# A change to a kernel

A Trainium2 kernel in raw Bass for eight cores. Each change is traced through the code before it is run; then its result is given, and at the end why.

## The inputs

From the reference program:

~~~python
D_MODEL = 1024
BATCH = 1
SEQ = 1024
DEPTH = 2
N_MIXERS = 4
HEAD_DIM = 64
N_HEADS = D_MODEL // HEAD_DIM
D_FF = 4 * D_MODEL
Q_BLOCK = 128
ROPE_THETA = 500000.0
ROT_DIM = HEAD_DIM // 4
RMS_EPS = 1e-6
NEG_INF = -1e30
FORCE_SCORE = 1e9
POOL_WINDOWS = (2, 4, 8, 16)
POOL_GROUP = D_MODEL // len(POOL_WINDOWS)
CONV_WIDTH = 3
NSA_KV_HEADS = 4
NSA_GROUP = N_HEADS // NSA_KV_HEADS
CMP_BLOCK = 32
CMP_STRIDE = 16
SLC_BLOCK = 64
SLC_TOPK = 16
WIN = 512
CMP_HIDDEN = 256
kernel_name = "hybrid_fox_pool_conv_nsa_trunk"
~~~

The reference program's inputs, by name, type and shape, before any split over the cores:

~~~text
x: float32 [1, 1024, 1024]
positions: int32 [1024]
l0_norm_mix: float32 [1024]
l0_fox_w_qkv: float32 [1024, 3072]
l0_fox_w_f: float32 [1024, 16]
l0_fox_b_f: float32 [16]
l0_fox_w_o: float32 [1024, 1024]
l0_norm_mlp: float32 [1024]
l0_mlp_w1: float32 [1024, 4096]
l0_mlp_w2: float32 [4096, 1024]
l1_norm_mix: float32 [1024]
l1_pool_w: float32 [4, 256, 256]
l1_pool_scale: float32 [1024]
l1_norm_mlp: float32 [1024]
l1_mlp_w1: float32 [1024, 4096]
l1_mlp_w2: float32 [4096, 1024]
l2_norm_mix: float32 [1024]
l2_conv_w_in: float32 [1024, 3072]
l2_conv_w: float32 [3, 1024]
l2_conv_w_out: float32 [1024, 1024]
l2_norm_mlp: float32 [1024]
l2_mlp_w1: float32 [1024, 4096]
l2_mlp_w2: float32 [4096, 1024]
l3_norm_mix: float32 [1024]
l3_nsa_w_in: float32 [1024, 2608]
l3_nsa_cmp_pe_k: float32 [32, 64]
l3_nsa_cmp_w1_k: float32 [2048, 256]
l3_nsa_cmp_w2_k: float32 [256, 64]
l3_nsa_cmp_pe_v: float32 [32, 64]
l3_nsa_cmp_w1_v: float32 [2048, 256]
l3_nsa_cmp_w2_v: float32 [256, 64]
l3_nsa_w_o: float32 [1024, 1024]
l3_norm_mlp: float32 [1024]
l3_mlp_w1: float32 [1024, 4096]
l3_mlp_w2: float32 [4096, 1024]
final_norm: float32 [1024]
~~~

## The kernel

This version passes the check below. Parts that the changes do not touch are left out, as marked.

~~~python
from contextlib import ExitStack
import itertools
import numpy as np
import concourse.bass as bass
from concourse import mybir
F32 = mybir.dt.float32
F32R = mybir.dt.float32r
ACT = mybir.ActivationFunctionType
ALU = mybir.AluOpType
CORES = 8
T = 1024
D = 1024
P = 128
KD = D // P
HEADS = 16
HD = 64
PAIRS = HEADS // 2
FF = 4096
NF = FF // P
WINDOWS = (2, 4, 8, 16)
HALO = max(WINDOWS)
OWN = T // CORES
QN = OWN + HALO
Q2 = 2 * QN
FIRST_Q = T - QN
NT = T // P
HALF = 512
V_WIDTHS = (384, 384, 256)
V_FIRST = (0, 3, 6)
V_BEHIND = 2
VG = V_WIDTHS[0] + HEADS
V0_ORDER = (4, 5, 6, 7, 0, 1, 2, 3)
X_PIECES = [(0, HALF, HALF + 2 * P), (0, HALF + 2 * P, T), (0, 0, HALF), (1, HALF, T), (1, 0, HALF)]
X_PIECES += [(k, 0, T) for k in range(2, KD)]
FIRST_PIECES = 3
X_LANDED = [sum(b - a for k2, a, b in X_PIECES[:n] if k2 == k) for n, (k, _, _) in enumerate(X_PIECES)]
SCALE = HD ** -0.5
EPS = 1e-6
NEG = -1e30
KB = 1024
ARENA = 206 * KB
RING_A, RING_B = 5, 16
SQ_BUFS = 3
STAT_BEHIND = 0
SPLIT_AHEAD = 14
STAT_AT = 14
O_EARLY = 2
O_AHEAD = 5
O_LAST = 4
GROUP = HALF // P
STACK = (slice(0, HALO), slice(32, 32 + HALO), slice(64, 64 + HALO))
STACKED = STACK[2].stop
GROUPS = NF // GROUP
FIRST_GROUPS = 3
KPAIRS = KD // 2
POOL_AT = 6
POOL_EARLY = 1
POOL_BEFORE_STAT = 2
WINDOWS_AHEAD = 4
IDLE_FIRST, IDLE_POOL = 3, 1
FIRST_LIMIT = 8
FIRST_AHEAD = 2
UP1_AHEAD = 15
TAIL_AHEAD = 8
# ... lines 65 to 85 left out
UNITS = unit_order()
U = {name: n for n, name in enumerate(UNITS)}
FIRST_B = U["o", 0]
PLAIN = ("o", "up0", "dn0")
SPLITS = list(itertools.accumulate(int(name[0] not in PLAIN) for name in UNITS))
UP1_ORDER = [name for name in UNITS if name[0] == "up1"]
def build(nc, weights, w_vg, x_t, x_own, b_f, gains, pool_scale, key_cols, mask, tri_in, ident_in, band_in, band_halo_in,
          gain_out, out):
    ctx = ExitStack()
    with ctx:
        def sem(name):
            return ctx.enter_context(nc.semaphore(name))
        base = (nc.sbuf_base + 31) // 32 * 32
        ctx.enter_context(nc.sbuf_tensor("arena", [P, ARENA // 4], F32))
        def at(name, shape, dt, off):
            return nc.alloc_sbuf_tensor_at(name, shape, dt, offset=base + off)
        ident = at("ident", [P, P], F32, 0)
        ones = at("ones", [P, P], F32, 1024)
# ... lines 104 to 116 left out
        GT = NT * HEADS
# ... lines 118 to 121 left out
        XG = 16 * KB
        xg = at("x_gain_parts", [P, 2 * KD * T], F32R, XG)
        VK = 80 * KB
        v_sb = [at(f"values{g}", [P, NT * n], F32, VK + off) for g, (n, off) in enumerate(zip(V_WIDTHS, (0, 20 * KB, 0)))]
        k_sb = at("keys", [P, T], F32, VK + 16 * KB)
        sq_x = [at(f"x_squares{i}", [P, T], F32, VK + 16 * KB + 4 * KB * i) for i in range(SQ_BUFS)]
        sq_sum = at("x_squares_sum", [P, T], F32, VK + 28 * KB)
        RA = 112 * KB
        LP = 144 * KB
# ... lines 131 to 136 left out
        OT = 180 * KB
        o_sb = at("attn_out", [P, PAIRS * QN], F32, OT)
        HT = 189 * KB
        q_sb = [at(f"queries{i}", [P, QN], F32, HT + 576 * i) for i in range(2)]
        SC = HT + 4608
        sum_tmp = [at(f"sum_tmp{i}", [P, NT * Q2 // 2], F32, off) for i, off in enumerate((SC, OT + 4608))]
        max_all = at("max_all", [P, Q2], F32, SC + 4608)
        rstd_row = at("rstd_row", [P, QN], F32, SC + 5760)
        row_inv = at("row_inv", [P, QN], F32, SC + 7488)
        q_half = at("q_half", [P, QN], F32, SC + 8640)
        diag = at("rstd_diagonals", [P, 2 * P], F32, SC)
# ... lines 148 to 169 left out
        def ring_slot(n, off):
            return (at(f"w_raw{n}", [P, 1024], F32, off), at(f"w_lo{n}", [P, 1024], F32R, off),
                    at(f"w_hi{n}", [P, 1024], F32R, off + 4 * KB))
        A_PLACES = [RA + 8 * KB * i for i in range(4)] + [LP + 27648]
# ... lines 174 to 176 left out
        def place_a(u):
            return (u + 2) % RING_A
# ... lines 179 to 184 left out
        def slot_of(u):
            if u < 2:
                return slot_first[u]
            return ring_a[place_a(u)] if u < FIRST_B else ring_b[(u - FIRST_B) % RING_B]
        ps = ctx.enter_context(nc.psum_tensor("acc", [P, 8 * HALF], F32))
        def bank(b, n=HALF):
            return ps[:, b * HALF:b * HALF + n]
# ... lines 192 to 205 left out
        diag_done, row_full, row_done = sem("diag_done"), sem("row_full"), sem("row_done")
        gate_step, gate_act = sem("gate_step"), sem("gate_act")
        col_full, ncol_done = sem("col_full"), sem("ncol_done")
        proj_full = sem("proj_full")
        v_done = sem("v_done")
        scale_done, k_done = sem("scale_done"), sem("k_done")
        q_half_done, q_step = sem("q_half_done"), sem("q_step")
        s_full, s_used, idle_ready = sem("s_full"), sem("s_used"), sem("idle_ready")
        max_step, max_done, sub_done, exp_done = sem("max_step"), sem("max_done"), sem("sub_done"), sem("exp_done")
        sum_step, sum_full, inv_done = sem("sum_step"), sem("sum_full"), sem("inv_done")
        pv_full, o_done = sem("pv_full"), sem("o_done")
# ... lines 217 to 231 left out
        y_out = [sem(f"y_out{i}") for i in range(2)]
        block = ctx.enter_context(nc.Block())
        proj = [("v", 0, t) for t in V0_ORDER] + [("k", 0, 0), ("q", 0), ("k", 0, 1)]
        for p in range(PAIRS - 1):
            proj += [("k", p + 1, 0), ("q", p + 1), ("k", p + 1, 1)]
            if p == V_BEHIND:
                proj += [("v", 1, t) for t in range(NT)]
        proj += [("v", 2, t) for t in range(NT)]
        PROJ = {name: n for n, name in enumerate(proj)}
        K1_BANK, COL_BANK = 7, 6
        LATER_V_BANKS = (4, 5, 0, 1, 2, 3, 4, 5)
        V_PAIR = {1: V_BEHIND, 2: PAIRS - 1}
        proj_banks = list(V0_ORDER)
        for name in proj[NT:]:
            if name[0] == "k" and name[2]:
                proj_banks.append(K1_BANK)
            elif name[0] == "v":
                proj_banks.append(LATER_V_BANKS[name[2]])
            else:
                proj_banks.append(9 - next(b for b in reversed(proj_banks) if b in (4, 5)))
        def proj_bank(n):
            return proj_banks[n]
        PV_BANKS = [6] * (PAIRS - 1) + [4]
        SUM_BANKS = [proj_bank(PROJ["q", p + 2]) for p in range(PAIRS - 2)] + [6, 5]
        def score_psum(t, half):
            return bank(t // 2 % 2 * 2 + half)[:, t % 2 * QN:(t % 2 + 1) * QN]
        def sum_psum(p):
            return bank(SUM_BANKS[p])[:, Q2:Q2 + QN]
        O_BANKS, DN0_BANKS = tuple(range(KD)), (6, 7)
        O_STAT_BANK, DN0_STAT_BANKS, POOL_STAT_BANK = 7, (4, 5), 5
        def z_psum(g):
            return bank(g)[:, 0:2 * P], bank(g)[0:HALO, 2 * P:4 * P]
        def pooled_psum(j):
            return bank(4 + j % 4, P)
        BAND_HALVES = [slice(i * 2 * OWN, (i + 1) * 2 * OWN) for i in range(2)]
        SS = VG + 16
        def xr_cols(j, first=0):
            return slice(j * QN + first, (j + 1) * QN)
        def tokens3(a, n, j0, j1, c0, c1):
            return a[:, :].rearrange("p (k n) -> p k n", n=n)[:, j0:j1, c0:c1]
        def up_banks(i):
            v = ps[:, 2 * (i % 3) * HALF:(2 * (i % 3) + 2) * HALF].rearrange("p (b n) -> p b n", n=HALF)
            return v[:, :, 0:QN]
# ... lines 275 to 309 left out
        LIMIT = split_limits()
        @block.sync
        def _(sp):
            def load_unit(u):
                if u < FIRST_B:
                    if u >= RING_A + 2:
                        sp.wait_ge(*used(u - RING_A))
                    elif u == 1:
                        sp.wait_ge(sq_done, KD - 1)
                        sp.wait_ge(xg_lo, len(X_PIECES) - 1)
                    elif u:
                        sp.wait_ge(proj_full, NT)
                    s = w_in_first[u] if u < 2 else w_in_a[place_a(u)]
                else:
                    b = u - FIRST_B
                    if b < 2:
                        sp.wait_ge(*used(a_left[b]))
                    elif b == 2:
                        sp.wait_ge(pv_full, V_FIRST[2])
                    elif b == 3:
                        sp.wait_ge(s_full, NT // 2 * PAIRS)
                    elif b < RING_B - 2:
                        sp.wait_ge(proj_full, len(proj))
                    elif b < RING_B:
                        sp.wait_ge(pv_full, PAIRS)
                    else:
                        sp.wait_ge(*used(u - RING_B))
                    s = w_in_b[b % RING_B]
                sp.dma_start(slot_of(u)[0][:, :], weights[u]).then_inc(s, 16)
            for n, (k, c0, c1) in enumerate(X_PIECES):
                c = slice(k * VG, (k + 1) * VG)
                if k and X_PIECES[n - 1][0] < k:
                    sp.dma_start(vg_raw[:, c], w_vg[k]).then_inc(vg_in[k], 16)
                piece = x_t[P * (k * T + X_LANDED[n]):P * (k * T + X_LANDED[n] + c1 - c0)]
                sp.dma_start(x_stage[k][:, c0:c1], piece.rearrange("(p t) -> p t", p=P)).then_inc(x_in[n], 16)
                if n == 0:
                    sp.dma_start(vg_raw[:, c], w_vg[k]).then_inc(vg_in[k], 16)
            load_unit(0)
            sp.dma_start(ident[:, :], ident_in).then_inc(ident_s, 16)
            sp.dma_start(mask_sb[:, :], mask).then_inc(mask_s, 16)
            sp.dma_start(bf_sb[:, :], b_f.to_broadcast([P, HEADS])).then_inc(bf_s, 16)
            sp.dma_start(keys_sb[:, :], key_cols).then_inc(keys_s, 16)
            sp.dma_start(tri[:, :], tri_in).then_inc(tri_s, 16)
            sp.dma_start(pscale_sb[:, :], pool_scale).then_inc(pscale_s, 16)
            sp.dma_start(band[:, :], band_in).then_inc(band_s, 16)
            sp.dma_start(band_halo[:, :], band_halo_in).then_inc(band_halo_s, 16)
            for u in range(1, RING_A):
                load_unit(u)
            for u in range(RING_A, len(UNITS)):
                load_unit(u)
                if u == RING_A + 1:
                    sp.wait_ge(ncol_done, 1)
                    sp.dma_start(xr[:, :], x_own).then_inc(xr_s, 16)
                if u == U["up1", FIRST_GROUPS, 0]:
                    sp.wait_ge(dn0_full, KD)
                    sp.dma_start(gain_row[:, :], gain_out.to_broadcast([P, D])).then_inc(gout_s, 16)
            for i in range(2):
                sp.wait_ge(y_done[i], 1)
                sp.dma_start(out[:, i * HALF:(i + 1) * HALF], y_nat[:, i * HALF:(i + 1) * HALF]).then_inc(y_out[i], 16)
            for i in range(2):
                sp.wait_ge(y_out[i], 16)
        @block.gpsimd
        def _(gp):
            gp.memset(ones[:, :], 1.0).then_inc(consts_ready, 1)
            gp.memset(idle_in[:, :], 1.0).then_inc(idle_ready, 1)
            gp.memset(gate_e[:, 0:HEADS], 0.0).then_inc(e_zeroed, 1)
            for p in range(PAIRS):
                gp.wait_ge(max_step, 3 * p + 3)
                gp.partition_all_reduce(max_all[:, :], max_tmp[p % 2][:, 0:Q2], P, bass.bass_isa.ReduceOp.max).then_inc(max_done, 1)
            n = KD * QN
            gp.wait_ge(x1_step, KD)
# ... lines 381 to 399 left out
        def split_wait(eng, u):
            if u < 2:
                eng.wait_ge(w_in_first[u], 16)
            elif u < FIRST_B:
                eng.wait_ge(w_in_a[place_a(u)], 16 * len(range(2, u + 1)[::-RING_A]))
            else:
                b = u - FIRST_B
                eng.wait_ge(w_in_b[b % RING_B], 16 * (b // RING_B + 1))
        @block.scalar
        def _(act):
            split_at = [0]
            def split_until(n):
                for u in range(split_at[0], min(n, len(UNITS))):
                    split_at[0] = u + 1
                    if UNITS[u][0] in PLAIN:
                        continue
                    raw, _, hi = slot_of(u)
                    split_wait(act, u)
                    act.activation(hi[:, :], raw[:, :], ACT.Copy).then_inc(w_hi, 1)
            def root(i, n, ms, rt):
                act.wait_ge(ms_done, i + 1)
                act.activation(rt[:, 0:n], ms[:, 0:n], ACT.Sqrt).then_inc(rt_done, 1)
            def v_part(q, t):
                n = PROJ["v", q, t]
                act.wait_ge(proj_full, n + 1)
                if q == 0:
                    act.wait_ge(gate_step, 1 if t >= 4 else 2)
                elif q == 2 and t == 0:
                    act.wait_ge(pv_full, V_FIRST[1])
                w = V_WIDTHS[q]
                act.activation(v_sb[q][:, t * w:(t + 1) * w], bank(proj_bank(n), w), ACT.Copy,
                               scale=rstd_col[:, t:t + 1]).then_inc(v_done, 1)
            def k_part(p, c):
                n = PROJ["k", p, c]
                act.wait_ge(proj_full, n + 1)
                act.activation(k_sb[:, c * HALF:(c + 1) * HALF], bank(proj_bank(n)), ACT.Copy).then_inc(k_done, 1)
            def q_halves(p):
                n = PROJ["q", p]
                act.wait_ge(proj_full, n + 1)
                if p:
                    act.wait_ge(q_step, 2 * p - 1)
                act.activation(q_half[:, :], ps[:, proj_bank(n) * HALF + QN:proj_bank(n) * HALF + Q2], ACT.Copy).then_inc(q_half_done, 1)
            act.dma_start(gain_sb[:, :], gains).then_inc(gains_s, 16)
            act.wait_ge(consts_ready, 1)
            act.activation(fin[:, 6:7], ones[:, 0:1], ACT.Sqrt).then_inc(consts_ready, 1)
            act.wait_ge(gains_s, 16)
            def weights_hi(k):
                c = slice(k * VG, (k + 1) * VG)
                act.wait_ge(vg_in[k], 16)
                act.activation(vg_hi[:, c], vg_raw[:, c], ACT.Copy).then_inc(vg_hi_done, 1)
            def squares(k):
                if k >= SQ_BUFS:
                    act.wait_ge(sq_added, max(1, k - SQ_BUFS))
                act.activation(sq_x[k % SQ_BUFS][:, :], x_stage[k][:, :], ACT.Square).then_inc(sq_done, 1)
            for n, (k, c0, c1) in enumerate(X_PIECES):
                if k and X_PIECES[n - 1][0] < k:
                    weights_hi(k)
                act.wait_ge(x_in[n], 16)
                act.activation(xg[:, k * T + c0:k * T + c1], x_stage[k][:, c0:c1], ACT.Copy, scale=gain_sb[:, k:k + 1]).then_inc(xg_hi, 1)
                if n == 0:
                    weights_hi(0)
# ... lines 461 to 466 left out
            for t in V0_ORDER:
                v_part(0, t)
            act.wait_ge(gate_step, 3)
            act.activation(gate_l[:, :], gate_z[:, :], ACT.Abs).then_inc(gate_act, 1)
            act.wait_ge(gate_act, 1)
            act.activation(gate_l[:, :], gate_l[:, :], ACT.Exp, scale=-1.0).then_inc(gate_act, 1)
            act.wait_ge(gate_act, 2)
            act.activation(gate_l[:, :], gate_l[:, :], ACT.Ln, bias=1.0).then_inc(gate_act, 1)
            act.wait_ge(row_full, 1)
            act.activation(rstd_row[:, :], bank(6)[:, 2 * P - QN:2 * P], ACT.Copy).then_inc(row_done, 1)
            k_part(0, 0)
            split_until(3)
            q_halves(0)
            split_until(4)
            k_part(0, 1)
            def logits(p, t):
                act.wait_ge(s_full, NT // 2 * p + t // 2 + 1)
                for half in range(2):
                    act.activation(logit[p % 2][:, t * Q2 + half * QN:t * Q2 + (half + 1) * QN], score_psum(t, half), ACT.Identity,
                                   bias=ncol[:, t * HEADS + 2 * p + half:t * HEADS + 2 * p + half + 1],
                                   scale=key_scale[:, t:t + 1]).then_inc(s_used, 1)
            def probs(p, h):
                act.wait_ge(sub_done, 2 * p + h + 1)
                c = slice(h * NT * Q2 // 2, (h + 1) * NT * Q2 // 2)
                act.activation(logit[p % 2][:, c], logit[p % 2][:, c], ACT.Exp).then_inc(exp_done, 1)
            act.wait_ge(ncol_done, 1)
            for t in range(4):
                logits(0, t)
# ... lines 495 to 501 left out
            q_halves(1)
            act.activation(fin[:, 6:7], ones[:, 0:1], ACT.Exp).then_inc(consts_ready, 1)
            split_until(7)
            k_part(1, 1)
# ... lines 506 to 544 left out
            for j in range(KD):
                split_until(LIMIT["o", j])
                act.wait_ge(x1_step, j + 1)
                act.activation(h_t[:, j * QN:(j + 1) * QN], xr[:, xr_cols(j)], ACT.Copy, scale=gain_sb[:, KD + j:KD + j + 1]).then_inc(h_done, 1)
            act.activation(fin[:, 6:7], ones[:, 0:1], ACT.Sqrt).then_inc(consts_ready, 1)
            for i in range(NF // 2):
                act.wait_ge(up_full, i + 1)
# ... lines 552 to 554 left out
            def z_part(g):
                act.wait_ge(z_full, g + 1)
                act.wait_ge(stacks_zeroed, len(WINDOWS))
                own, halo = z_psum(g)
                act.activation(z_stack[g][STACK[0], :], halo, ACT.Copy).then_inc(z_hi_done, 1)
                act.activation(z_hi[:, g * 2 * P:(g + 1) * 2 * P], own, ACT.Copy).then_inc(z_hi_done, 1)
                act.wait_ge(z_hi_done, 2 * g + 1)
                act.activation(z_stack[g][STACK[2], :], z_stack[g][STACK[0], :].bitcast(F32), ACT.Copy).then_inc(z_twice_done, 1)
            for j in range(KD):
                act.wait_ge(x2_step, 2 * j + 2)
# ... lines 565 to 577 left out
            for c in BAND_HALVES:
                act.activation(band_hi[:, c], band[:, c], ACT.Copy, scale=pool_rstd[:, 0:1]).then_inc(band_hi_done, 1)
                if c.start == 0:
                    act.wait_ge(stacks_zeroed, len(WINDOWS) + 1)
# ... lines 582 to 595 left out
            def positive(c):
                act.wait_ge(up1_used, UP1_ORDER.index(("up1", c, KPAIRS - 1)) + 1)
                if c >= 3:
                    act.wait_ge(turned, c - 2)
                act.activation(hid_nat[c % 3][:, :], bank(c % 4), ACT.Relu).then_inc(relu1, 1)
                act.wait_ge(relu1, c + 1)
                act.activation(hid_nat[c % 3][:, :], hid_nat[c % 3][:, :], ACT.Square).then_inc(sq1, 1)
            def hid1_part(c):
                act.wait_ge(turned, c + 1)
                if c >= 3:
                    act.wait_ge(dn1_used, GROUP * (c - 2))
                act.activation(tokens3(hid1[c % 3], 2 * OWN, 0, GROUP, 0, OWN), bank(4 + c % 2).rearrange("p (i n) -> p i n", n=OWN),
                               ACT.Copy).then_inc(hid1_hi, 1)
# ... lines 609 to 629 left out
        def _(dve):
            split_at = [0]
            def split_until(n):
                for u in range(split_at[0], min(n, len(UNITS))):
                    split_at[0] = u + 1
                    if UNITS[u][0] in PLAIN:
                        continue
                    raw, lo, hi = slot_of(u)
                    dve.wait_ge(w_hi, SPLITS[u])
                    dve.tensor_tensor(lo[:, :], raw[:, :], hi[:, :].bitcast(F32), ALU.subtract).then_inc(w_lo, 1)
# ... lines 640 to 652 left out
            def q_scaled(p):
                dve.wait_ge(q_half_done, p + 1)
                dve.tensor_tensor(q_sb[p % 2][:, :], bank(proj_bank(PROJ["q", p]), QN), q_half[:, :], ALU.add).then_inc(q_step, 1)
                dve.wait_ge(q_step, 2 * p + 1)
                if p == 0:
                    dve.wait_ge(row_done, 1)
                dve.tensor_tensor(q_sb[p % 2][:, :], q_sb[p % 2][:, :], rstd_row[:, :], ALU.mult).then_inc(q_step, 1)
            def squares_sum(k):
                if k >= 2:
                    dve.wait_ge(sq_added, k - 1)
                dve.wait_ge(sq_done, k + 1)
                dve.tensor_tensor(sq_sum[:, :], (sq_x[0] if k == 1 else sq_sum)[:, :], sq_x[k % SQ_BUFS][:, :], ALU.add).then_inc(sq_added, 1)
            def weights_lo(k):
                c = slice(k * VG, (k + 1) * VG)
                dve.wait_ge(vg_hi_done, k + 1)
                dve.tensor_tensor(vg_lo[:, c], vg_raw[:, c], vg_hi[:, c].bitcast(F32), ALU.subtract).then_inc(vg_lo_done, 1)
# ... lines 669 to 685 left out
            def gate_rows(t0, t1):
                dve.tensor_tensor(g3(gate_z)[:, t0:t1], ps[:, :].rearrange("p (t n) -> p t n", n=HALF)[:, t0:t1, V_WIDTHS[0]:VG],
                                  rstd_col[:, t0:t1].unsqueeze(2).broadcast_to([P, t1 - t0, HEADS]), ALU.mult).then_inc(gate_step, 1)
# ... lines 689 to 719 left out
            def inverse_sums(p):
                dve.wait_ge(sum_full, p + 1)
                if p:
                    dve.wait_ge(o_done, p)
                dve.reciprocal(row_inv[:, :], sum_psum(p)).then_inc(inv_done, 1)
            def attn_out(p):
                dve.wait_ge(inv_done, p + 1)
                dve.wait_ge(pv_full, p + 1)
                dve.tensor_tensor(o_sb[:, p * QN:(p + 1) * QN], bank(PV_BANKS[p], QN), row_inv[:, :], ALU.mult).then_inc(o_done, 1)
# ... lines 729 to 743 left out
            def shifted(p, h):
                dve.wait_ge(max_done, p + 1)
                v = logit[p % 2][:, :].rearrange("p (t n) -> p t n", n=Q2)[:, h * NT // 2:(h + 1) * NT // 2, :]
                dve.tensor_tensor(v, v, max_all[:, :].unsqueeze(1).broadcast_to([P, NT // 2, Q2]),
                                  ALU.subtract).then_inc(sub_done, 1)
            def sums(p):
                n = NT * Q2
                dve.wait_ge(exp_done, 2 * p + 2)
                if p > 1:
                    dve.wait_ge(sum_full, p - 1)
                for step in range(3):
                    n //= 2
                    if step:
                        dve.wait_ge(sum_step, 3 * p + step)
                    a = logit[p % 2] if step == 0 else sum_tmp[p % 2]
                    dve.tensor_tensor(sum_tmp[p % 2][:, 0:n], a[:, 0:n], a[:, n:2 * n], ALU.add).then_inc(sum_step, 1)
# ... lines 760 to 811 left out
            def z_part(g):
                own, halo = z_psum(g)
                c = slice(g * 2 * P, (g + 1) * 2 * P)
                dve.wait_ge(z_hi_done, 2 * g + 2)
                dve.tensor_tensor(z_lo[:, c], own, z_hi[:, c].bitcast(F32), ALU.subtract).then_inc(z_lo_done, 1)
                dve.tensor_tensor(z_stack[g][STACK[1], :], halo, z_stack[g][STACK[0], :].bitcast(F32), ALU.subtract).then_inc(z_lo_done, 1)
# ... lines 818 to 834 left out
            for i, c in enumerate(BAND_HALVES):
                dve.wait_ge(band_hi_done, 1 if i == 0 else 4)
                dve.scalar_tensor_tensor(band_lo[:, c], band[:, c], pool_rstd[:, 0:1], band_hi[:, c].bitcast(F32), ALU.mult,
                                         ALU.subtract).then_inc(band_lo_done, 1)
# ... lines 839 to 842 left out
            def m_part(j):
                dve.wait_ge(m_hi, j + 1)
                dve.scalar_tensor_tensor(m_t[:, j * 2 * OWN + OWN:(j + 1) * 2 * OWN], xr[:, xr_cols(j, HALO)],
                                         gain_sb[:, 3 * KD + j:3 * KD + j + 1], m_t[:, j * 2 * OWN:j * 2 * OWN + OWN].bitcast(F32),
                                         ALU.mult, ALU.subtract).then_inc(m_lo, 1)
# ... lines 848 to 858 left out
            def hid1_part(c):
                dve.wait_ge(hid1_hi, c + 1)
                h = hid1[c % 3]
                dve.tensor_tensor(tokens3(h, 2 * OWN, 0, GROUP, OWN, 2 * OWN), bank(4 + c % 2).rearrange("p (i n) -> p i n", n=OWN),
                                  tokens3(h, 2 * OWN, 0, GROUP, 0, OWN).bitcast(F32), ALU.subtract).then_inc(hid1_lo, 1)
# ... lines 864 to 897 left out
            dve.tensor_scalar(fin[:, 6:7], nw, r0, None, ALU.mult).then_inc(fin_step, 1)
            dve.wait_ge(fin_step, 6)
            dve.scalar_tensor_tensor(y_nat[:, HALF:D], y_nat[:, HALF:D], fin[:, 6:7], gain_row[:, HALF:D], ALU.mult,
                                     ALU.mult).then_inc(y_done[1], 1)
        @block.tensor
        def _(pe):
            xg_hi_t = lambda k, c0, n: xg[:, k * T + c0:k * T + c0 + n]
            xg_lo_t = lambda k, c0, n: xg[:, (KD + k) * T + c0:(KD + k) * T + c0 + n]
            def bank_free(n):
                if proj_bank(n) < 4:
                    pe.wait_ge(s_used, 2 * NT * (V_PAIR[proj[n][1]] + 1) - 4 * (proj_bank(n) < 2))
                    return
                if proj[n][0] == "q" and proj[n][1] > 2:
                    pe.wait_ge(inv_done, proj[n][1] - 2)
                elif proj[n][0] == "v" and proj_bank(n) in SUM_BANKS[:PAIRS - 2]:
                    pe.wait_ge(inv_done, min(V_PAIR[proj[n][1]], PAIRS - 2))
                name = proj[max(m for m in range(n) if proj_bank(m) == proj_bank(n))]
                pe.wait_ge(*{"v": lambda: (v_done, NT * name[1] + (V0_ORDER.index(name[2]) if name[1] == 0 else name[2]) + 1),
                             "k": lambda: (k_done, 2 * name[1] + name[2] + 1),
                             "q": lambda: (q_step, 2 * name[1] + 1)}[name[0]]())
            def value_step(q, t, k):
                n = PROJ["v", q, t]
                dst = bank(proj_bank(n), V_WIDTHS[q])
                if k == 0:
                    bank_free(n)
                if q == 1:
                    dst = dst.rearrange("p (s n) -> p s n", s=3)
                    slots = parts_a[:, 0:3 * 2048].rearrange("p (s n) -> p s n", s=3)
                    lo, hi = slots[:, :, k * P:(k + 1) * P], slots[:, :, 1024 + k * P:1024 + (k + 1) * P]
                    if t == 0 and k == 0:
                        pe.wait_ge(w_lo, U["v", 1, 2] + 1)
                else:
                    u = U["v", 2, k // 4]
                    c = slice(k % 4 * V_WIDTHS[2], (k % 4 + 1) * V_WIDTHS[2])
                    lo, hi = (w[:, c] for w in slot_of(u)[1:])
                    if t == 0 and k % 4 == 0:
                        pe.wait_ge(w_lo, u + 1)
                pe.matmul(dst, xg_hi_t(k, t * P, P), hi, start=(k == 0), stop=False)
                pe.matmul(dst, xg_lo_t(k, t * P, P), hi, start=False, stop=False)
                mm = pe.matmul(dst, xg_hi_t(k, t * P, P), lo, start=False, stop=(k == KD - 1))
                if k == KD - 1:
                    mm.then_inc(proj_full, 1)
            def values(q, t):
                for k in range(KD):
                    value_step(q, t, k)
            def key_step(p, c, k):
                n = PROJ["k", p, c]
                u = U["k", p]
                _, lo, hi = slot_of(u)
                if k == 0:
                    bank_free(n)
                    if c == 0:
                        pe.wait_ge(w_lo, SPLITS[u])
                w = slice(k * P, (k + 1) * P)
                pe.matmul(bank(proj_bank(n)), hi[:, w], xg_hi_t(k, c * HALF, HALF), start=(k == 0), stop=False)
                pe.matmul(bank(proj_bank(n)), hi[:, w], xg_lo_t(k, c * HALF, HALF), start=False, stop=False)
                mm = pe.matmul(bank(proj_bank(n)), lo[:, w], xg_hi_t(k, c * HALF, HALF), start=False, stop=(k == KD - 1))
                if k == KD - 1:
                    mm.then_inc(proj_full, 1)
            def keys(p, c):
                for k in range(KD):
                    key_step(p, c, k)
            def queries(p):
                n = PROJ["q", p]
                bank_free(n)
                u = U["q", p]
                _, lo, hi = slot_of(u)
                pe.wait_ge(w_lo, SPLITS[u])
                both = xg[:, :].rearrange("p (h k t) -> p h k t", h=2, k=KD)
                for k in range(KD):
                    w = slice(k * P, (k + 1) * P)
                    wide = lambda: pe.matmul(bank(proj_bank(n), Q2).rearrange("p (h n) -> p h n", h=2), hi[:, w],
                                             both[:, :, k, FIRST_Q:T], start=(k == 0), stop=(k == KD - 1))
                    if k == 0:
                        wide()
                    pe.matmul(bank(proj_bank(n), QN), lo[:, w], xg_hi_t(k, FIRST_Q, QN), start=False, stop=False)
                    if k:
                        mm = wide()
                mm.then_inc(proj_full, 1)
            def sums(p):
                pe.wait_ge(sum_step, 3 * p + 3)
                if p < PAIRS - 2:
                    pe.wait_ge(q_step, 2 * (p + 2) + 1)
                if p == PAIRS - 2:
                    pe.wait_ge(o_done, p)
                if p == PAIRS - 1:
                    pe.wait_ge(v_done, NT * len(V_WIDTHS))
                for half in range(2):
                    mm = pe.matmul(sum_psum(p)[half * HD:(half + 1) * HD, :], ones[:, 0:HD], sum_tmp[p % 2][:, half * QN:(half + 1) * QN],
                                   start=True, stop=True)
                mm.then_inc(sum_full, 1)
            def scores(p):
                pe.wait_ge(q_step, 2 * p + 2)
                for c in range(2):
                    pe.wait_ge(k_done, 2 * p + c + 1)
                    for b in (2 * c, 2 * c + 1):
                        done = NT // 2 * p + b
                        if done >= 2:
                            pe.wait_ge(s_used, 4 * (done - 1))
                        if p == V_BEHIND + 1 and b < 2:
                            pe.wait_ge(v_done, NT + LATER_V_BANKS.index(2 * b + 1) + 1)
                        for t in (2 * b, 2 * b + 1):
                            for half in range(2):
                                r = slice(half * HD, (half + 1) * HD)
                                mm = pe.matmul(score_psum(t, half), k_sb[r, t * P:(t + 1) * P], q_sb[p % 2][r, :], start=True, stop=True)
                        mm.then_inc(s_full, 1)
                    if p < PAIRS - 1:
                        for k in range(4 * c, 4 * c + 4):
                            key_step(p + 1, 0, k)
                    else:
                        for k in range(KD):
                            value_step(2, c, k)
            def weighted_values(p):
                if PV_BANKS[p] in PV_BANKS[:p]:
                    pe.wait_ge(o_done, p)
                if PV_BANKS[p] == SUM_BANKS[p]:
                    pe.wait_ge(inv_done, p + 1)
                out_v = bank(PV_BANKS[p], QN)
                g = max(i for i, first in enumerate(V_FIRST) if first <= p)
                for t in range(NT):
                    pe.wait_ge(v_done, NT * g + t + 1 if g else NT)
                    if t % 4 == 0:
                        pe.wait_ge(exp_done, 2 * p + t // 4 + 1)
                    for half in range(2):
                        c, q = t * V_WIDTHS[g] + (p - V_FIRST[g]) * P + half * HD, t * Q2 + half * QN
                        mm = pe.matmul(out_v[half * HD:(half + 1) * HD, :], v_sb[g][:, c:c + HD], logit[p % 2][:, q:q + QN],
                                       start=(t == 0), stop=(t == NT - 1))
                mm.then_inc(pv_full, 1)
            def idle(b, n, src):
                for _ in range(n):
                    pe.matmul(bank(b), ones[:, :], src[:, :], start=True, stop=True)
# ... lines 1029 to 1032 left out
                def first_row(tiles):
                    pe.wait_ge(vg_hi_done, 1)
                    pe.wait_ge(xg_hi, n + 1)
                    for t in tiles:
                        pe.matmul(bank(t, VG), xg_hi_t(0, t * P, P), vg_hi[:, 0:VG], start=True, stop=False)
                    pe.wait_ge(xg_lo, n + 1)
                    for t in tiles:
                        pe.matmul(bank(t, VG), xg_lo_t(0, t * P, P), vg_hi[:, 0:VG], start=False, stop=False)
                    pe.wait_ge(vg_lo_done, 1)
                    for t in tiles:
                        pe.matmul(bank(t, VG), xg_hi_t(0, t * P, P), vg_lo[:, 0:VG], start=False, stop=False)
# ... lines 1044 to 1053 left out
                        mm.then_inc(proj_full, 1)
                        if t == V0_ORDER[STAT_BEHIND]:
                            pe.wait_ge(sq_added, KD - 1)
                            for tile in range(NT):
                                mm = pe.matmul(bank(V0_ORDER[0])[:, SS + tile:SS + tile + 1], sq_sum[:, tile * P:(tile + 1) * P], ones[:, 0:1],
                                               start=True, stop=True)
                            mm.then_inc(stat_full, 1)
            keys(0, 0)
            pe.wait_ge(diag_done, 1)
            pe.wait_ge(v_done, V0_ORDER.index(6) + 1)
            pe.matmul(bank(6, 2 * P), ones[:, :], diag[:, :], start=True, stop=True).then_inc(row_full, 1)
            queries(0)
            keys(0, 1)
            pe.wait_ge(v_done, NT)
            pe.wait_ge(tri_s, 16)
            pe.wait_ge(row_done, 1)
            pe.wait_ge(gate_step, 6 + NT - 1)
            pe.matmul(bank(COL_BANK, GT), tri[:, :], gate_a[:, :], start=True, stop=False)
            pe.matmul(bank(COL_BANK, GT), ones[:, :], gate_e[:, :], start=False, stop=True).then_inc(col_full, 1)
            for p in range(PAIRS):
                scores(p)
                if p < PAIRS - 1:
                    queries(p + 1)
                    keys(p + 1, 1)
                    if p:
                        sums(p - 1)
                        weighted_values(p - 1)
                    if p == V_BEHIND:
                        for t in range(NT):
                            values(1, t)
                else:
                    sums(p - 1)
                    for t in range(2, NT):
                        values(2, t)
                    weighted_values(p - 1)
                    sums(p)
                    weighted_values(p)
            pe.wait_ge(s_used, 2 * NT * PAIRS)
            def attn_product(j, k):
                u = U["o", j]
                if k == 0:
                    split_wait(pe, u)
                if j == 0 or k == PAIRS - 1:
                    pe.wait_ge(o_done, k + 1)
                mm = pe.matmul(bank(O_BANKS[j], QN), slot_of(u)[0][:, k * P:(k + 1) * P], o_sb[:, k * QN:(k + 1) * QN],
                               start=(k == 0), stop=(k == PAIRS - 1))
                if k == PAIRS - 1:
                    mm.then_inc(o_full, 1)
# ... lines 1102 to 1109 left out
            def up(f, k):
# ... lines 1111 to 1116 left out
                if f == 0:
                    pe.wait_ge(h_done, max(k + 1, 2))
                mm = pe.matmul(bank(2 * (i % 3) + half, QN), slot_of(u)[0][:, k * P:(k + 1) * P], h_t[:, k * QN:(k + 1) * QN],
                               start=(k == 0), stop=(k == KD - 1))
# ... lines 1121 to 1125 left out
            for f in range(2, NF):
                for k in range(KD):
                    up(f, k)
                if f == STAT_AT:
                    pe.wait_ge(sq1_step, 4)
                    pe.matmul(bank(O_STAT_BANK, QN), ones[:, :], sq_r[:, 0:QN], start=True, stop=True).then_inc(o_stat, 1)
            def pool_product(g):
                u = U["pool", g // 2]
# ... lines 1134 to 1146 left out
            def pool_windows(j):
# ... lines 1148 to 1154 left out
                pe.wait_ge(band_hi_done, 3)
                pe.wait_ge(band_lo_done, 2 if g < 2 else 3)
                if j >= 4:
                    pe.wait_ge(x3_done, j - 3)
                pe.matmul(out_p, z_hi[:, z], band_hi[:, own], start=True, stop=False)
                pe.matmul(halo_p, z_stack[g][:, zh], band_stack[:, halo], start=False, stop=False)
                pe.matmul(out_p, z_hi[:, z], band_lo[:, own], start=False, stop=False)
                pe.matmul(out_p, z_lo[:, z], band_hi[:, own], start=False, stop=True).then_inc(pooled, 1)
            pe.wait_ge(inv1_step, 1)
            for j in range(KD):
                if j >= 2:
                    pe.wait_ge(x2_step, 2 * (j - 2) + 1)
                for part in range(NF // KD):
                    u = U["dn0", j, part]
                    split_wait(pe, u)
                    for kk in range(KD):
# ... lines 1171 to 1173 left out
                        mm = pe.matmul(bank(DN0_BANKS[j % 2], QN), slot_of(u)[0][:, kk * P:(kk + 1) * P], hid[:, k * QN:(k + 1) * QN],
                                       start=(k == 0), stop=(k == NF - 1))
                    mm.then_inc(*((dn0_used, 1) if part < NF // KD - 1 else (dn0_full, 1)))
                if j == POOL_AT:
                    for g in range(POOL_EARLY):
                        pool_product(g)
            def stat(first, last, start):
                for i, c in enumerate((HALO, 0)):
                    mm = pe.matmul(bank(DN0_STAT_BANKS[i], 1), sq_r[:, first + c:first + c + P], ones[:, 0:1], start=start, stop=last)
                mm.then_inc(dn0_stat, 1)
# ... lines 1184 to 1205 left out
            def turn(c):
                pe.wait_ge(sq1, c + 1)
                if c >= 2:
                    pe.wait_ge(hid1_lo, c - 1)
                else:
                    pe.wait_ge(nat_done, c + 1)
                if c == 1:
                    pe.wait_ge(inv3_step, 1)
                for i in range(GROUP):
                    mm = pe.transpose(bank(4 + c % 2)[:, i * P:(i + 1) * P], hid_nat[c % 3][:, i * P:(i + 1) * P], ident[:, :])
                mm.then_inc(turned, 1)
# ... lines 1217 to 1289 left out
    def tiles(w, c0, n):
        return w.reshape(-1, P, w.shape[1])[:, :, c0:c0 + n].transpose(1, 0, 2).reshape(P, -1)
# ... lines 1292 to 1304 left out
def kernel(**inputs):
# ... lines 1306 to 1320 left out
    for core in range(CORES):
# ... lines 1322 to 1333 left out
    args = [nc.dram_tensor(f"in_{n}", cores[0][n].shape, F32, kind="ExternalInput").ap() for n in names]
    args.append(nc.dram_tensor("out", (OWN, D), F32, kind="ExternalOutput").ap())
# ... lines 1336 to 1339 left out
~~~

## The check

Each version is built for the chip and then run in the instruction-level simulator with its race detector on. The run must end, and the outputs must be finite and agree with the reference within bounds. A version can fail by a data race, a semaphore race, a deadlock, NaN or inf, wrong values, a read of memory that it has not written, or a refusal by the build. The simulator fills memory that was never written with NaN and refuses most reads of bytes that still belong to an earlier tile.

## Change 1, to the kernel above

~~~diff
--- before.py
+++ after.py
@@ -238,23 +238,28 @@
                 proj += [("v", 1, t) for t in range(NT)]
         proj += [("v", 2, t) for t in range(NT)]
         PROJ = {name: n for n, name in enumerate(proj)}
-        K1_BANK, COL_BANK = 7, 6
-        LATER_V_BANKS = (4, 5, 0, 1, 2, 3, 4, 5)
-        V_PAIR = {1: V_BEHIND, 2: PAIRS - 1}
+        ROW_BANK, COL_BANK = 5, 6
+        K0_BANK, Q_BANK, K1_BANK = 7, 6, 0
+        FIRST_BANKS = {("k", 0, 0): 4, ("q", 0): 6, ("k", 0, 1): 7}
+        LATER_V_BANKS = {1: (1, 2, 3, 4, 5, 1, 6, 7), 2: (7, 6, 0, 1, 2, 3, 4, 5)}
         proj_banks = list(V0_ORDER)
         for name in proj[NT:]:
-            if name[0] == "k" and name[2]:
-                proj_banks.append(K1_BANK)
+            if name in FIRST_BANKS:
+                proj_banks.append(FIRST_BANKS[name])
             elif name[0] == "v":
-                proj_banks.append(LATER_V_BANKS[name[2]])
+                proj_banks.append(LATER_V_BANKS[name[1]][name[2]])
             else:
-                proj_banks.append(9 - next(b for b in reversed(proj_banks) if b in (4, 5)))
+                proj_banks.append(Q_BANK if name[0] == "q" else K1_BANK if name[2] else K0_BANK)
         def proj_bank(n):
             return proj_banks[n]
-        PV_BANKS = [6] * (PAIRS - 1) + [4]
-        SUM_BANKS = [proj_bank(PROJ["q", p + 2]) for p in range(PAIRS - 2)] + [6, 5]
+        PV_BANKS = [Q_BANK] * (PAIRS - 1) + [4]
+        SUM_BANKS = [K0_BANK] * (PAIRS - 1) + [5]
+        TILES = 3
         def score_psum(t, half):
-            return bank(t // 2 % 2 * 2 + half)[:, t % 2 * QN:(t % 2 + 1) * QN]
+            return bank(TILES * half + t // TILES)[:, t % TILES * QN:(t % TILES + 1) * QN]
+        def bank_evicted(p, b):
+            half, i = divmod(b, TILES)
+            return 2 * NT * p + 2 * min(TILES * i + TILES - 1, NT - 1) + half + 1
         def sum_psum(p):
             return bank(SUM_BANKS[p])[:, Q2:Q2 + QN]
         O_BANKS, DN0_BANKS = tuple(range(KD)), (6, 7)
@@ -473,7 +478,7 @@
             act.wait_ge(gate_act, 2)
             act.activation(gate_l[:, :], gate_l[:, :], ACT.Ln, bias=1.0).then_inc(gate_act, 1)
             act.wait_ge(row_full, 1)
-            act.activation(rstd_row[:, :], bank(6)[:, 2 * P - QN:2 * P], ACT.Copy).then_inc(row_done, 1)
+            act.activation(rstd_row[:, :], bank(ROW_BANK)[:, 2 * P - QN:2 * P], ACT.Copy).then_inc(row_done, 1)
             k_part(0, 0)
             split_until(3)
             q_halves(0)
@@ -904,17 +909,36 @@
             xg_hi_t = lambda k, c0, n: xg[:, k * T + c0:k * T + c0 + n]
             xg_lo_t = lambda k, c0, n: xg[:, (KD + k) * T + c0:(KD + k) * T + c0 + n]
             def bank_free(n):
-                if proj_bank(n) < 4:
-                    pe.wait_ge(s_used, 2 * NT * (V_PAIR[proj[n][1]] + 1) - 4 * (proj_bank(n) < 2))
-                    return
-                if proj[n][0] == "q" and proj[n][1] > 2:
-                    pe.wait_ge(inv_done, proj[n][1] - 2)
-                elif proj[n][0] == "v" and proj_bank(n) in SUM_BANKS[:PAIRS - 2]:
-                    pe.wait_ge(inv_done, min(V_PAIR[proj[n][1]], PAIRS - 2))
-                name = proj[max(m for m in range(n) if proj_bank(m) == proj_bank(n))]
-                pe.wait_ge(*{"v": lambda: (v_done, NT * name[1] + (V0_ORDER.index(name[2]) if name[1] == 0 else name[2]) + 1),
-                             "k": lambda: (k_done, 2 * name[1] + name[2] + 1),
-                             "q": lambda: (q_step, 2 * name[1] + 1)}[name[0]]())
+                name, b = proj[n], proj_bank(n)
+                kind, p = name[0], name[1]
+                if kind != "v" and p == 0:
+                    pe.wait_ge(v_done, V0_ORDER.index(b) + 1)
+                elif kind == "k" and name[2]:
+                    pe.wait_ge(s_used, bank_evicted(p - 1, K1_BANK))
+                elif kind == "k":
+                    if p < 3:
+                        pe.wait_ge(k_done, 2 * p)
+                    else:
+                        pe.wait_ge(inv_done, p - 2)
+                    if p == V_BEHIND + 2:
+                        pe.wait_ge(v_done, 2 * NT)
+                elif kind == "q":
+                    if p == 1:
+                        pe.wait_ge(ncol_done, 1)
+                    elif p == 2:
+                        pe.wait_ge(q_step, 2 * p - 1)
+                    else:
+                        pe.wait_ge(o_done, p - 2)
+                    if p == V_BEHIND + 2:
+                        pe.wait_ge(v_done, 2 * NT - 1)
+                elif b == Q_BANK:
+                    pe.wait_ge(o_done, V_BEHIND if p == 1 else PAIRS - 2)
+                elif b == K0_BANK:
+                    pe.wait_ge(inv_done, V_BEHIND if p == 1 else PAIRS - 2)
+                elif p == 1 and b in LATER_V_BANKS[1][:name[2]]:
+                    pe.wait_ge(v_done, NT + LATER_V_BANKS[1].index(b) + 1)
+                else:
+                    pe.wait_ge(s_used, bank_evicted(V_BEHIND if p == 1 else PAIRS - 1, b))
             def value_step(q, t, k):
                 n = PROJ["v", q, t]
                 dst = bank(proj_bank(n), V_WIDTHS[q])
@@ -977,41 +1001,29 @@
             def sums(p):
                 pe.wait_ge(sum_step, 3 * p + 3)
                 if p < PAIRS - 2:
-                    pe.wait_ge(q_step, 2 * (p + 2) + 1)
-                if p == PAIRS - 2:
-                    pe.wait_ge(o_done, p)
-                if p == PAIRS - 1:
-                    pe.wait_ge(v_done, NT * len(V_WIDTHS))
+                    pe.wait_ge(k_done, 2 * (p + 2) + 1)
+                else:
+                    pe.wait_ge(v_done, 2 * NT + (1 if p == PAIRS - 2 else NT))
                 for half in range(2):
                     mm = pe.matmul(sum_psum(p)[half * HD:(half + 1) * HD, :], ones[:, 0:HD], sum_tmp[p % 2][:, half * QN:(half + 1) * QN],
                                    start=True, stop=True)
                 mm.then_inc(sum_full, 1)
             def scores(p):
                 pe.wait_ge(q_step, 2 * p + 2)
-                for c in range(2):
-                    pe.wait_ge(k_done, 2 * p + c + 1)
-                    for b in (2 * c, 2 * c + 1):
-                        done = NT // 2 * p + b
-                        if done >= 2:
-                            pe.wait_ge(s_used, 4 * (done - 1))
-                        if p == V_BEHIND + 1 and b < 2:
-                            pe.wait_ge(v_done, NT + LATER_V_BANKS.index(2 * b + 1) + 1)
-                        for t in (2 * b, 2 * b + 1):
-                            for half in range(2):
-                                r = slice(half * HD, (half + 1) * HD)
-                                mm = pe.matmul(score_psum(t, half), k_sb[r, t * P:(t + 1) * P], q_sb[p % 2][r, :], start=True, stop=True)
+                pe.wait_ge(k_done, 2 * p + 2)
+                if p:
+                    pe.wait_ge(s_used, 2 * NT * p)
+                if p == V_BEHIND + 1:
+                    pe.wait_ge(v_done, NT + 6)
+                for t in range(NT):
+                    for half in range(2):
+                        r = slice(half * HD, (half + 1) * HD)
+                        mm = pe.matmul(score_psum(t, half), k_sb[r, t * P:(t + 1) * P], q_sb[p % 2][r, :], start=True, stop=True)
+                    if t % 2:
                         mm.then_inc(s_full, 1)
-                    if p < PAIRS - 1:
-                        for k in range(4 * c, 4 * c + 4):
-                            key_step(p + 1, 0, k)
-                    else:
-                        for k in range(KD):
-                            value_step(2, c, k)
             def weighted_values(p):
-                if PV_BANKS[p] in PV_BANKS[:p]:
-                    pe.wait_ge(o_done, p)
-                if PV_BANKS[p] == SUM_BANKS[p]:
-                    pe.wait_ge(inv_done, p + 1)
+                if p < PAIRS - 2:
+                    pe.wait_ge(q_step, 2 * (p + 2) + 1)
                 out_v = bank(PV_BANKS[p], QN)
                 g = max(i for i, first in enumerate(V_FIRST) if first <= p)
                 for t in range(NT):
@@ -1060,19 +1072,21 @@
                             mm.then_inc(stat_full, 1)
             keys(0, 0)
             pe.wait_ge(diag_done, 1)
-            pe.wait_ge(v_done, V0_ORDER.index(6) + 1)
-            pe.matmul(bank(6, 2 * P), ones[:, :], diag[:, :], start=True, stop=True).then_inc(row_full, 1)
+            pe.wait_ge(v_done, V0_ORDER.index(ROW_BANK) + 1)
+            pe.matmul(bank(ROW_BANK, 2 * P), ones[:, :], diag[:, :], start=True, stop=True).then_inc(row_full, 1)
             queries(0)
             keys(0, 1)
             pe.wait_ge(v_done, NT)
             pe.wait_ge(tri_s, 16)
             pe.wait_ge(row_done, 1)
             pe.wait_ge(gate_step, 6 + NT - 1)
+            pe.wait_ge(q_step, 1)
             pe.matmul(bank(COL_BANK, GT), tri[:, :], gate_a[:, :], start=True, stop=False)
             pe.matmul(bank(COL_BANK, GT), ones[:, :], gate_e[:, :], start=False, stop=True).then_inc(col_full, 1)
             for p in range(PAIRS):
                 scores(p)
                 if p < PAIRS - 1:
+                    keys(p + 1, 0)
                     queries(p + 1)
                     keys(p + 1, 1)
                     if p:
@@ -1082,6 +1096,8 @@
                         for t in range(NT):
                             values(1, t)
                 else:
+                    for t in range(2):
+                        values(2, t)
                     sums(p - 1)
                     for t in range(2, NT):
                         values(2, t)
~~~

### Trace

1. The diff in order.
 - Bank plan: row 5, COL 6, k0 7, q 6, k1 0. First uses are k(0,0)=4, q(0)=6, k(0,1)=7. Later values have their own tables, PV is 6 (last 4) and sums are 7 (last 5).
 - `score_psum`: three tiles per bank over banks 0 to 5. `bank_evicted` is new.
 - ACT reads `rstd_row` from bank 5.
 - `bank_free` is rewritten with k_done, inv_done, ncol_done, q_step, o_done, v_done and s_used.
 - `sums` waits on k_done or v_done.
 - `scores` loses the per-pair s_used waits and the interleaved key and value steps.
 - `weighted_values` loses its o_done and inv_done waits and gains a q_step wait.
 - The row matmul moves, and COL waits q_step 1.
 - The main loop calls `keys(p + 1, 0)` and the first two `values(2, t)` after the scores.

2. Shapes. QN = 128+16 = 144 and Q2 = 288. Three tiles take 432 of 512 fp32 columns, so each fits its bank. For half 0, t 0..2 is bank 0, 3..5 is bank 1, 6..7 is bank 2. Half 1 gives banks 3, 4, 5. Each output starts at column 0, 144 or 288, inside a bank. The operands stay legal for TensorE.

3. First uses. Is bank 5 free for the row matmul? It waits `V0_ORDER.index(5)+1` = 2, and `v_part(0, 5)` is the second eviction. That eviction itself waits gate_step 1, so the gate columns 384:400 of banks 4 to 7 are read. k(0,0) waits v_done 1, q(0) waits 3, and k(0,1) waits 4, each matching its bank's place in the order. COL in bank 6 waits q_step 1, which follows q_half_done, so both q readers are finished. Scores(0) comes after row_done, v_done 8 and k_done 2, so banks 0 to 5 are empty.

4. Steady keys and queries.
 - `keys(1,1)` overwrites bank 0 after s_used `bank_evicted(0,0)` = 0+4+0+1 = 5, exactly logits t=2, half 0. `keys(4,1)` waits 48+5 = 53.
 - `keys(4,0)` waits inv_done 2 and v_done 16; bank 7's last writer was v(1,7), and sums(1) was read before that.
 - `queries(4)` waits o_done 2 and v_done 15, covering PV(1) and v(1,6) in bank 6.
 - `sums(3)` writes bank 7 after k_done 11, when k(5,0) is out. `weighted_values(3)` waits q_step 11, after q(5) is read.

 The rotation between phases is sound.

5. Middle values. v(1,0) in bank 1 waits 32+10+1 = 43. v(1,5) reuses bank 1 after v_done 9. v(1,6) waits o_done 2 and v(1,7) waits inv_done 2. Scores(3) then waits v_done 14, which covers banks 1 to 5. These agree.

6. Last pair. v(2,0) in bank 7 waits inv_done 6, v(2,1) in bank 6 waits o_done 6, and sums(6) waits v_done 17. Does `weighted_values(6)` wait for v(2,1) to leave bank 6? At t=0 it waits v_done 16+0+1 = 17 and exp_done 13, then writes bank 6. v(2,1)'s eviction is v_done 18, asked for only at t=1. PE has also passed s_used 128 in v(2,7). Whether ACT places `v_part(2, 1)` before the matching logits or probs is in left-out lines, so this stays possible only. Sums(7) waits v_done 24, which also covers bank 4 for the last PV.

7. Could a new wait close a cycle? COL needs `q_scaled(0)` before ncol on the DVE queue. `queries(p + 1)` needs `attn_out(p - 2)` before `q_scaled(p + 1)`. Those orders lie in left-out lines, so nothing is concluded.

8. Inside one pair's scores the increment is still
 `if t % 2: mm.then_inc(s_full, 1)`
 and the reader is still
 `act.wait_ge(s_full, NT // 2 * p + t // 2 + 1)`.
 Before the change a pair t, t+1 filled a bank per half, and the next writer of that bank waited s_used. What happens with three tiles per bank? For p=1: t=0 and t=1 write columns 0:288 of banks 0 and 3, and s_full becomes 5. ACT's `logits(1, 0)` waits for exactly 5 and reads bank 0, columns 0:144, then bank 3. PE goes straight on to t=2, writing columns 288:432 of bank 0 and then of bank 3, with no wait between.

9. Is there any wait that separates them? PE's only waits in `scores(1)` stand before the t loop: q_step 4, k_done 4, s_used 16. ACT's wait of 5 does not cover t=2, which is counted in s_full 6. The bytes are disjoint, but the bank is the same. The PSUM page of the Trainium skill says that a TensorE write and a ScalarE read in one bank and quadrant at once collide even at disjoint columns, and that guarding must be by bank.
 The half-0 score writes partitions 0 to 127, as does the ACT read, so every quadrant is shared.

10. Does it repeat? After t=3, s_full 6 releases reads of t=2 (banks 0, 3) and t=3 (bank 1, and bank 4 for half 1), while PE writes t=4 and t=5 into banks 1 and 4. After t=5, PE writes t=6, 7 in banks 2 and 5, where no released tile lies. So two of the three boundaries overlap, for every pair. For p=0 ACT may be held on ncol_done long enough to miss the window in time, though nothing orders it there either. For later pairs scores start once s_used 16p is reached, so ACT may already be waiting at s_full.

11. Weighing. The phase-to-phase rotation holds. The bank 6 edge at `weighted_values(6)` and the queue-order cycles depend on unseen lines. The score banks are different: the printed increment, wait and bank formula leave ACT reading a bank that PE is still filling, in all eight pairs. The forecast is a reported PSUM bank conflict in the scores, without NaN and without a stall coming first.

Verdict before the run: it fails with a data race (chance of passing: 14 in 100).

### Result

The version failed with a data race.

~~~text
PsumBankConflict: PSUM bank conflict (core 0): Activation READ(acc) and the earlier PE WRITE(acc) both use PSUM bank 0, partitions 0-31, and nothing orders them: the earlier instruction is PE instruction #275 and engine Activation is only synchronized with PE instructions through #274.
Prior Instruction I-2469 :  PE Matmult out=[dt.float32@acc_set+288:[[4096, 128], [1, 144]]] in=[dt.float32@queries0_96_set:[[144, 64], [1, 144]], dt.float32@keys_75_set+256:[[1024, 64], [1, 128]]] start_tensor_calc=True stop_tensor_calc=True tile_size=(64, 128) tile_position=(0, 0) 
Current Instruction I-718 : ACT Activation wait:S[s_full]>=1 out=[dt.float32@logit0_91_set:[[2304, 128], [1, 144]]] in=[dt.float32@acc_set:[[4096, 128], [1, 144]], dt.float32@neg_decay_cols_54_set:[[128, 128], [1, 1]], dt.float32@key_scale_59_set:[[8, 128], [1, 1]], 0] func=ActivationFunctionType.Identity  update:S[s_used]++1
~~~

## Trying a fix

Steps 8 to 10 found it: `logits(0, 0)` waits `s_full` 1, PE #274, and reads bank 0 while PE #275 writes tile 2 at column 288. The reader must wait past its bank's last tile. Step 6's bank 6 reuse needs v(2,1)'s eviction, `v_done` 18.

~~~diff
--- before.py
+++ after.py
@@ -486,5 +486,5 @@
             k_part(0, 1)
             def logits(p, t):
-                act.wait_ge(s_full, NT // 2 * p + t // 2 + 1)
+                act.wait_ge(s_full, NT // 2 * p + min(t // TILES * TILES + TILES - 1, NT - 1) // 2 + 1)
                 for half in range(2):
                     act.activation(logit[p % 2][:, t * Q2 + half * QN:t * Q2 + (half + 1) * QN], score_psum(t, half), ACT.Identity,
@@ -1025,4 +1025,6 @@
                 if p < PAIRS - 2:
                     pe.wait_ge(q_step, 2 * (p + 2) + 1)
+                if p == PAIRS - 2:
+                    pe.wait_ge(v_done, 2 * NT + 2)
                 out_v = bank(PV_BANKS[p], QN)
                 g = max(i for i, first in enumerate(V_FIRST) if first <= p)
~~~

Tiles 0 to 2 now wait for count 2 of the pair, tiles 3 to 5 for 3, tiles 6 and 7 for 4, so no released bank is still being filled. The totals of `s_full` stay, and the score loop holds no inner wait, so no cycle arises there. `v_done` 18 was awaited at t=1 anyway. The remaining risk is the left-out DVE order against the new `o_done` waits in `bank_free`, which could still deadlock. Chance of passing: 64 in 100.

The patched version passed the check.

The run confirms the later `s_full` counts and shows no cycle in the simulator; the patched version was not run on a chip. The first hunk cures the fault and keeps the bank plan, but tiles 0 to 2 also wait for tile 3, in another bank, giving up that overlap. Moving the increment from `if t % 2:` to each bank's last tile would avoid it, but `s_full` would then rise three times a pair, so the wait in `logits` and `sp.wait_ge(s_full, NT // 2 * PAIRS)` would have to be recounted. The `v_done` hunk was not tested alone.

## Why change 1 failed

The deciding rule, in the message and in the PSUM page of the Trainium skill, goes by bank and quadrant, not by address. Before the change two tiles filled a bank per half, `s_full` rose once they were in, and PE waited for `s_used` `4 * (done - 1)` before it used the bank again. That page adds that colliding readers mostly get wrong data, so a run on a chip risks that and the collision error whenever the two overlap in time.

The trace in hindsight. The forecast was right, and steps 8 to 10 decided it. Step 10 doubted that pair 0 would overlap in time, but added that nothing orders it there; the checker reported exactly pair 0.

The bank 6 doubt of step 6 is a second edge that the printed lines do not supply at t=0. Whether left-out ACT lines supply it is not shown, and no run tested it alone. The patched version adds the wait there.

The queue-order question of step 7 also rested on left-out lines. The patched version keeps those waits and ends in the simulator, so there is no cycle there.

To carry over. When a change packs more tiles into a PSUM bank, compare the tiles per bank with the tiles per full-semaphore increment and with the reader's wait formula. Disjoint columns do not separate a TensorE write from a ScalarE read in that bank and quadrant.
